# Two-layer modulated trunk with state-space and gated multi-head branches

A Trainium2 kernel in Tile, and a series of changes to it. Each change is traced through the code, then its result is given.

Each of the two layers normalises and modulates `x_t`, splits it into high and low float32r halves, and projects it with three matmuls per product. A state-space branch builds its block operators in `s5_prep`, scans chunk states in `st`, and passes `Ud` and `Yd` through DRAM. A head branch first makes convolved inputs, gates and values, then runs a second loop over heads for queries, keys, scores and the output gate. TensorE accumulates in PSUM, ScalarE and VectorE evacuate, and weights stream in by DMA from the sync queue. Most SBUF tiles share tag `m` of pool `mp` (37 slots) or tag `s` of pool `sp` (10 slots); tracked reads, writes and slot releases order the engines.

## The inputs

The reference program's inputs, by name, type and shape:

~~~text
x: float32 [1, 512, 1024]
c: float32 [1, 1024]
norm_gain: float32 [2, 1024]
w_mod: float32 [2, 1024, 3072]
b_mod: float32 [2, 3072]
w_in: float32 [2, 1024, 5120]
ssm_lambda_re: float32 [2, 64, 64]
ssm_lambda_im: float32 [2, 64, 64]
ssm_log_dt: float32 [2, 64]
ssm_b_re: float32 [2, 64, 64, 16]
ssm_b_im: float32 [2, 64, 64, 16]
ssm_c_re: float32 [2, 64, 16, 64]
ssm_c_im: float32 [2, 64, 16, 64]
ssm_d: float32 [2, 1024]
ssm_w_glu: float32 [2, 1024, 1024]
ssm_b_glu: float32 [2, 1024]
ssm_out_gain: float32 [2, 1024]
m_conv_w: float32 [2, 4, 1024]
m_conv_b: float32 [2, 1024]
m_wq: float32 [2, 4, 256, 256]
m_wk: float32 [2, 4, 256, 256]
m_wv: float32 [2, 4, 256, 256]
m_w_gates: float32 [2, 3072, 8]
m_b_igate: float32 [2, 4]
m_b_fgate: float32 [2, 4]
m_norm_gain: float32 [2, 1024]
m_skip: float32 [2, 1024]
w_out: float32 [2, 2048, 1024]
final_gain: float32 [1024]
~~~

## The kernel

This version passes the check below.

~~~python
import math
from contextlib import ExitStack
import concourse.bass as bass
import concourse.tile as tile
from concourse import mybir
from concourse._compat import with_exitstack
from concourse.masks import make_identity
F32 = mybir.dt.float32
F32R = mybir.dt.float32r
I32 = mybir.dt.int32
AF = mybir.ActivationFunctionType
ALU = mybir.AluOpType
PSUM = bass.MemoryType.PSUM
DRAM = bass.MemoryType.DRAM
P = 128
D = 1024
T = 512
KT = D // P
NL = 2
H = 4
DH = 256
G = 64
NS = 64
CG = 16
LCH = 8
NCH = T // LCH
EPS = 1e-6
_VEC = [("norm_gain", 8), ("b_mod", 24), ("b_glu", 8), ("out_gain", 8), ("conv_w", 32),
        ("conv_b", 8), ("m_gain", 8), ("skip", 8), ("final_gain", 8)]
VO = {}
_o = 0
for _n, _w in _VEC:
    VO[_n] = _o
    _o += _w
NV = _o
NM = 37
NSS = 10
@with_exitstack
def hybrid_trunk(ctx: ExitStack, tc: tile.TileContext, xT, c_col, vecs, w_mod, w_in, w_glu, w_out,
                 wqkv, wqkvT, wg, gb, s5p, s5b, s5c, s5d, outT, dbg=None):
    nc = tc.nc
    V, S, PE, GP, SY = nc.vector, nc.scalar, nc.tensor, nc.gpsimd, nc.sync
    const = ctx.enter_context(tc.tile_pool(name="const", bufs=1))
    mp = ctx.enter_context(tc.tile_pool(name="mp", bufs=NM))
    sp = ctx.enter_context(tc.tile_pool(name="sp", bufs=NSS))
    big = ctx.enter_context(tc.tile_pool(name="big", bufs=1))
    small = ctx.enter_context(tc.tile_pool(name="small", bufs=2))
    pp = ctx.enter_context(tc.tile_pool(name="pp", bufs=3, space=PSUM))
    pq = ctx.enter_context(tc.tile_pool(name="pq", bufs=4, space=PSUM))
    pg = ctx.enter_context(tc.tile_pool(name="pg", bufs=1, space=PSUM))
    dr = ctx.enter_context(tc.tile_pool(name="dr", bufs=1, space=DRAM))
    def mt(shape, dt=F32, name="m"):
        return mp.tile(shape, dt, tag="m", name=name)
    def st_(shape, dt=F32, name="s"):
        return sp.tile(shape, dt, tag="s", name=name)
    def ptile(shape, name="q"):
        return pq.tile(shape, F32, tag="q", name=name)
    def r32(ap):
        return ap.bitcast(F32)
    def split(hi, lo, src, scale=None, bias=None):
        S.activation(out=hi, in_=src, func=AF.Copy)
        V.tensor_tensor(out=lo, in0=src, in1=r32(hi), op=ALU.subtract)
    def rsqrt(out, x, shape):
        y = out
        V.tensor_scalar(out=y.bitcast(I32), in0=x.bitcast(I32), scalar1=-0.5,
                        scalar2=1597463007.0, op0=ALU.mult, op1=ALU.add)
        t = small.tile(shape, F32, tag="rs_t", name="rs_t")
        for _ in range(3):
            V.tensor_tensor(out=t, in0=y, in1=y, op=ALU.mult)
            V.scalar_tensor_tensor(out=t, in0=t, scalar=-0.5, in1=x, op0=ALU.mult, op1=ALU.mult)
            V.scalar_tensor_tensor(out=y, in0=t, scalar=1.5, in1=y, op0=ALU.add, op1=ALU.mult)
    ident = const.tile([P, P], F32, name="ident")
    make_identity(nc, ident)
    zeros = const.tile([P, T], F32, name="zeros")
    V.memset(zeros, 0.0)
    ones = const.tile([P, 2], F32, name="ones")
    V.memset(ones, 1.0)
    inv_d = const.tile([P, 1], F32, name="inv_d")
    V.memset(inv_d, 1.0 / D)
    sgn = const.tile([P, 1], F32, name="sgn")
    V.memset(sgn[0:64], -1.0)
    V.memset(sgn[64:128], 1.0)
    maskneg = const.tile([P, P], F32, name="maskneg")
    V.memset(maskneg, 0.0)
    GP.affine_select(out=maskneg, in_=maskneg, pattern=[[1, P]], base=0, channel_multiplier=-1,
                     compare_op=ALU.is_ge, fill=-1e30)
    onehot = const.tile([H, H, P], F32, name="onehot")
    V.tensor_copy(out=onehot, in_=ident[0:H, 0:H].unsqueeze(2).to_broadcast([H, H, P]))
    vec = const.tile([P, NL, NV], F32, name="vec")
    SY.dma_start(out=vec, in_=vecs.rearrange("l p v -> p l v"))
    ccol = const.tile([P, KT], F32, name="ccol")
    SY.dma_start(out=ccol, in_=c_col)
    gbt = const.tile([H, NL, 2], F32, name="gbt")
    SY.dma_start(out=gbt, in_=gb.rearrange("l h t -> h l t"))
    spar = const.tile([P, NL, 3, G], F32, name="spar")
    SY.dma_start(out=spar, in_=s5p.rearrange("l p t g -> p l t g"))
    def vcol(l, name, i):
        o = VO[name] + i
        return vec[:, l, o:o + 1]
    sc_t = const.tile([P, KT], F32, name="sc_t")
    S.activation(out=sc_t, in_=ccol, func=AF.Tanh, scale=0.5)
    silc = const.tile([P, KT], F32, name="silc")
    V.scalar_tensor_tensor(out=silc, in0=sc_t, scalar=1.0, in1=ccol, op0=ALU.add, op1=ALU.mult)
    V.tensor_scalar(out=silc, in0=silc, scalar1=0.5, scalar2=None, op0=ALU.mult)
    hb_glu = const.tile([P, NL, KT], F32, name="hb_glu")
    hskip = const.tile([P, NL, KT], F32, name="hskip")
    hgain = const.tile([P, NL, KT], F32, name="hgain")
    for dst, nm in ((hb_glu, "b_glu"), (hskip, "skip"), (hgain, "out_gain")):
        V.tensor_scalar(out=dst, in0=vec[:, :, VO[nm]:VO[nm] + KT], scalar1=0.5, scalar2=None,
                        op0=ALU.mult)
    Bp = [dr.tile([P, G, P], F32, name=f"Bp{l}") for l in range(NL)]
    Cp = [dr.tile([P, G, P], F32, name=f"Cp{l}") for l in range(NL)]
    Dp = [dr.tile([P, G, P], F32, name=f"Dp{l}") for l in range(NL)]
    K2 = [dr.tile([CG, G, 2 * LCH - 1, CG], F32, name=f"K2{l}") for l in range(NL)]
    Ud = [dr.tile([LCH, D, NCH], F32, name=f"Ud{l}") for l in range(NL)]
    Yd = [dr.tile([LCH, D, NCH], F32, name=f"Yd{l}") for l in range(NL)]
    X1 = dr.tile([D, T], F32, name="X1")
    a8r = const.tile([P, NL, 2, 32], F32, name="a8r")
    a8i = const.tile([P, NL, 2, 32], F32, name="a8i")
    def s5_params(l):
        cnt = [0]
        def w_(shape=(P, G)):
            cnt[0] += 1
            return small.tile(list(shape), F32, tag=f"par{cnt[0]}", bufs=1, name=f"par{cnt[0]}")
        pw_ = mt([P, 2, G, 8], name="pw")
        tw = mt([P, 2, G, 8], name="tw")
        t0 = w_((P, 2, G))
        lre, lim, ldt = spar[:, l, 0], spar[:, l, 1], spar[:, l, 2]
        dt, mag, ph, n, sn, cs, ar, ai = (w_() for _ in range(8))
        S.activation(out=dt, in_=ldt, func=AF.Exp)
        V.tensor_tensor(out=mag, in0=lre, in1=dt, op=ALU.mult)
        S.activation(out=mag, in_=mag, func=AF.Exp)
        V.tensor_tensor(out=ph, in0=lim, in1=dt, op=ALU.mult)
        magic = 1.5 * 2.0 ** 23
        V.tensor_scalar(out=n, in0=ph, scalar1=1.0 / (2 * math.pi), scalar2=magic,
                        op0=ALU.mult, op1=ALU.add)
        V.tensor_scalar(out=n, in0=n, scalar1=magic, scalar2=None, op0=ALU.subtract)
        c1 = 6.28125
        c2 = math.floor((2 * math.pi - c1) * 2 ** 22) / 2 ** 22
        c3 = 2 * math.pi - c1 - c2
        for cc in (c1, c2, c3):
            V.scalar_tensor_tensor(out=ph, in0=n, scalar=-cc, in1=ph, op0=ALU.mult, op1=ALU.add)
        V.tensor_scalar(out=ph, in0=ph, scalar1=0.5, scalar2=None, op0=ALU.mult)
        S.activation(out=cs, in_=ph, func=AF.Abs)
        V.tensor_scalar(out=cs, in0=cs, scalar1=-1.0, scalar2=math.pi / 2, op0=ALU.mult, op1=ALU.add)
        S.activation(out=sn, in_=ph, func=AF.Sin)
        S.activation(out=cs, in_=cs, func=AF.Sin)
        V.tensor_tensor(out=ai, in0=sn, in1=cs, op=ALU.mult)
        V.scalar_tensor_tensor(out=ai, in0=ai, scalar=2.0, in1=mag, op0=ALU.mult, op1=ALU.mult)
        V.tensor_tensor(out=sn, in0=sn, in1=sn, op=ALU.mult)
        V.tensor_scalar(out=sn, in0=sn, scalar1=-2.0, scalar2=1.0, op0=ALU.mult, op1=ALU.add)
        V.tensor_tensor(out=ar, in0=sn, in1=mag, op=ALU.mult)
        pr, pi = pw_[:, 0], pw_[:, 1]
        V.memset(pr[:, :, 0], 1.0)
        V.memset(pi[:, :, 0], 0.0)
        V.tensor_copy(out=pr[:, :, 1], in_=ar)
        V.tensor_copy(out=pi[:, :, 1], in_=ai)
        u = st_([P, G, 8], name="pu")
        def cmul(orr, oi, xr, xi, yr, yi, uu):
            V.tensor_tensor(out=orr, in0=xr, in1=yr, op=ALU.mult)
            V.tensor_tensor(out=uu, in0=xi, in1=yi, op=ALU.mult)
            V.tensor_tensor(out=orr, in0=orr, in1=uu, op=ALU.subtract)
            V.tensor_tensor(out=oi, in0=xr, in1=yi, op=ALU.mult)
            V.tensor_tensor(out=uu, in0=xi, in1=yr, op=ALU.mult)
            V.tensor_tensor(out=oi, in0=oi, in1=uu, op=ALU.add)
        for k, w in ((1, 1), (2, 2), (4, 3)):
            shp = [P, G, w]
            o = slice(k + 1, k + 1 + w)
            i = slice(1, 1 + w)
            cmul(pr[:, :, o], pi[:, :, o], pr[:, :, i], pi[:, :, i],
                 pr[:, :, k:k + 1].to_broadcast(shp), pi[:, :, k:k + 1].to_broadcast(shp), u[:, :, 0:w])
        e8r, e8i = w_(), w_()
        cmul(e8r, e8i, pr[:, :, 4], pi[:, :, 4], pr[:, :, 4], pi[:, :, 4], u[:, :, 0])
        for g2 in range(2):
            ps = slice(64 * g2, 64 * g2 + 64)
            gs = slice(32 * g2, 32 * g2 + 32)
            for r in range(2):
                V.tensor_copy(out=a8r[ps, l, r, :], in_=e8r[ps, gs])
                V.tensor_scalar(out=a8i[ps, l, r, :], in0=e8i[ps, gs],
                                scalar1=(-1.0, 1.0)[r], scalar2=None, op0=ALU.mult)
        den, t, am, cr, ci = (w_() for _ in range(5))
        V.tensor_tensor(out=den, in0=lre, in1=lre, op=ALU.mult)
        V.tensor_tensor(out=t, in0=lim, in1=lim, op=ALU.mult)
        V.tensor_tensor(out=den, in0=den, in1=t, op=ALU.add)
        V.reciprocal(out=den, in_=den)
        V.tensor_scalar(out=am, in0=ar, scalar1=-1.0, scalar2=None, op0=ALU.add)
        V.tensor_tensor(out=cr, in0=am, in1=lre, op=ALU.mult)
        V.tensor_tensor(out=t, in0=ai, in1=lim, op=ALU.mult)
        V.tensor_tensor(out=cr, in0=cr, in1=t, op=ALU.add)
        V.tensor_tensor(out=cr, in0=cr, in1=den, op=ALU.mult)
        V.tensor_tensor(out=ci, in0=ai, in1=lre, op=ALU.mult)
        V.tensor_tensor(out=t, in0=am, in1=lim, op=ALU.mult)
        V.tensor_tensor(out=ci, in0=ci, in1=t, op=ALU.subtract)
        V.tensor_tensor(out=ci, in0=ci, in1=den, op=ALU.mult)
        wr, wi = st_([P, G, 8], name="wr"), st_([P, G, 8], name="wi")
        def arrange(o1, o2, xr, xi):
            V.tensor_copy(out=o1[0:64], in_=xr[0:64])
            V.tensor_scalar(out=o1[64:128], in0=xi[64:128], scalar1=-1.0, scalar2=None, op0=ALU.mult)
            V.tensor_scalar(out=o2[0:64], in0=xi[0:64], scalar1=-1.0, scalar2=None, op0=ALU.mult)
            V.tensor_scalar(out=o2[64:128], in0=xr[64:128], scalar1=-1.0, scalar2=None, op0=ALU.mult)
        arrange(t0[:, 0], t0[:, 1], cr, ci)
        c1r, c1i = w_(), w_()
        cmul(c1r, c1i, cr, ci, ar, ai, u[:, :, 0])
        shp = [P, G, 8]
        cmul(wr, wi, pr, pi, c1r.unsqueeze(2).to_broadcast(shp), c1i.unsqueeze(2).to_broadcast(shp), u)
        arrange(tw[:, 0], tw[:, 1], wr, wi)
        V.tensor_scalar(out=pi, in0=pi, scalar1=sgn, scalar2=None, op0=ALU.mult)
        return pw_, t0, tw
    def zero_k2(l):
        z = zeros[0:CG, 0:(LCH - 1) * CG]
        SY.dma_start(out=K2[l][:, :, 0:LCH - 1, :].rearrange("c g k d -> c g (k d)"),
                     in_=z.unsqueeze(1).to_broadcast([CG, G, (LCH - 1) * CG]))
    GB = 8
    def s5_prep(l):
        pw_, t0, tw = s5_params(l)
        kt = mt([P, G, CG], name="kt")
        for b in range(G // GB):
            gs = slice(b * GB, b * GB + GB)
            bt_in = st_([P, 2, GB, CG], name="bt_in")
            SY.dma_start(out=bt_in, in_=s5b[l, :, :, gs, :])
            ct_in = st_([P, 2, GB, CG], name="ct_in")
            SY.dma_start(out=ct_in, in_=s5c[l, :, :, gs, :])
            shp = [P, GB, LCH, CG]
            bt = mt(shp, name="bt")
            bu = mt(shp, name="bu")
            def pw(tl, i):
                return tl[:, i, gs, :].unsqueeze(3).to_broadcast(shp)
            def par(tl, i):
                return tl[:, i].unsqueeze(2).to_broadcast(shp)
            def pc(i):
                return t0[:, i, gs].unsqueeze(2).to_broadcast([P, GB, CG])
            V.tensor_tensor(out=bt, in0=pw(pw_, 0), in1=par(bt_in, 0), op=ALU.mult)
            V.tensor_tensor(out=bu, in0=pw(pw_, 1), in1=par(bt_in, 1), op=ALU.mult)
            V.tensor_tensor(out=bt, in0=bt, in1=bu, op=ALU.add)
            c0 = small.tile([P, GB, CG], F32, tag="c0", name="c0")
            c0u = small.tile([P, GB, CG], F32, tag="c0u", name="c0u")
            GP.tensor_tensor(out=c0, in0=pc(0), in1=ct_in[:, 0], op=ALU.mult)
            GP.tensor_tensor(out=c0u, in0=pc(1), in1=ct_in[:, 1], op=ALU.mult)
            GP.tensor_tensor(out=c0, in0=c0, in1=c0u, op=ALU.add)
            cc = mt(shp, name="cc")
            cu = mt(shp, name="cu")
            GP.tensor_tensor(out=cc, in0=pw(tw, 0), in1=par(ct_in, 0), op=ALU.mult)
            GP.tensor_tensor(out=cu, in0=pw(tw, 1), in1=par(ct_in, 1), op=ALU.mult)
            GP.tensor_tensor(out=cc, in0=cc, in1=cu, op=ALU.add)
            SY.dma_start(out=Cp[l][:, gs, :], in_=cc.rearrange("p g k c -> p g (k c)"))
            kps = ptile([P, GB, CG], "kps")
            for g in range(GB):
                PE.matmul(kps[:, g, :], lhsT=bt[:, g].rearrange("p k c -> p (k c)"),
                          rhs=c0[:, g, :], start=True, stop=True)
            S.activation(out=kt[:, gs, :], in_=kps, func=AF.Copy)
            bp = mt([P, GB, P], name="bp")
            for hf in range(2):
                tp = ptile([P, 4, P], "tp")
                for g in range(4):
                    PE.transpose(tp[:, g, :], bt[:, 4 * hf + g].rearrange("p k c -> p (k c)"), ident)
                S.activation(out=bp[:, 4 * hf:4 * hf + 4, :], in_=tp, func=AF.Copy)
            SY.dma_start(out=Bp[l][:, gs, :], in_=bp)
            yield
        dd = small.tile([CG, G], F32, tag="dd", name="dd")
        SY.dma_start(out=dd, in_=s5d[l])
        ddg = mt([CG, G, CG], name="ddg")
        V.tensor_tensor(out=ddg, in0=dd.unsqueeze(2).to_broadcast([CG, G, CG]),
                        in1=ident[0:CG, 0:CG].unsqueeze(1).to_broadcast([CG, G, CG]), op=ALU.mult)
        V.tensor_tensor(out=kt[0:CG], in0=kt[0:CG], in1=ddg, op=ALU.add)
        for tau in range(LCH):
            SY.dma_start(out=K2[l][:, :, LCH - 1 + tau, :], in_=kt[tau * CG:(tau + 1) * CG])
        for u in range(LCH):
            SY.dma_start(out=Dp[l][u * CG:(u + 1) * CG],
                         in_=K2[l][:, :, u:u + LCH, :].rearrange("c g k d -> c g (k d)"))
        yield
    modc = const.tile([P, NL, 24], F32, name="modc")
    def mod_part(l, part):
        acc = mt([P, D], name="macc")
        for k in range(KT):
            wt = mt([P, D], name="wmod")
            SY.dma_start(out=wt, in_=w_mod[l, k * P:(k + 1) * P, part * D:(part + 1) * D])
            if k == 0:
                V.tensor_scalar(out=acc, in0=wt, scalar1=silc[:, 0:1], scalar2=None, op0=ALU.mult)
            else:
                V.scalar_tensor_tensor(out=acc, in0=wt, scalar=silc[:, k:k + 1], in1=acc,
                                       op0=ALU.mult, op1=ALU.add)
        ps = ptile([P, KT], "mps")
        for m in range(KT):
            PE.matmul(ps[:, m:m + 1], lhsT=acc[:, m * P:(m + 1) * P], rhs=ones[:, 0:1],
                      start=True, stop=True)
        o = VO["b_mod"] + part * KT
        V.tensor_tensor(out=modc[:, l, part * KT:(part + 1) * KT], in0=ps, in1=vec[:, l, o:o + KT],
                        op=ALU.add)
        if part == 1:
            g = VO["norm_gain"]
            V.scalar_tensor_tensor(out=modc[:, l, 8:16], in0=modc[:, l, 8:16], scalar=1.0,
                                   in1=vec[:, l, g:g + 8], op0=ALU.add, op1=ALU.mult)
    def rstd_rows(acc, eps, mul=1.0):
        ss = ptile([P, 4], "ss")
        for j in range(4):
            PE.matmul(ss[:, j:j + 1], lhsT=acc[:, j * P:(j + 1) * P], rhs=inv_d, start=True, stop=True)
        xs = small.tile([P, 4], F32, tag="ss_x", name="ss_x")
        V.tensor_scalar(out=xs, in0=ss, scalar1=eps, scalar2=None, op0=ALU.add)
        rs = small.tile([P, 4], F32, tag="ss_r", name="ss_r")
        rsqrt(rs, xs, [P, 4])
        row = ptile([P, T], "row")
        for j in range(4):
            PE.matmul(row[:, j * P:(j + 1) * P], lhsT=rs[:, j:j + 1].to_broadcast([P, P]), rhs=ident,
                      start=True, stop=True)
        return row
    def sumsq(acc, x, first):
        if first:
            S.activation(out=acc, in_=x, func=AF.Square)
        else:
            q = st_([P, T], name="sq")
            S.activation(out=q, in_=x, func=AF.Square)
            GP.tensor_tensor(out=acc, in0=acc, in1=q, op=ALU.add)
    def load_w(src, name):
        raw = mt([P, KT, P], name="wr_" + name)
        SY.dma_start(out=raw, in_=src.rearrange("(k p) n -> p k n", p=P))
        hi = mt([P, KT, P], F32R, name="wh_" + name)
        lo = mt([P, KT, P], F32R, name="wl_" + name)
        split(hi, lo, raw)
        return hi, lo
    def mm3(ps, w, a, first, last):
        PE.matmul(ps, lhsT=w[0], rhs=a[0], start=first, stop=False)
        PE.matmul(ps, lhsT=w[0], rhs=a[1], start=False, stop=False)
        PE.matmul(ps, lhsT=w[1], rhs=a[0], start=False, stop=last)
    def proj(ps, w, acts, first=True, last=True):
        for k in range(KT):
            mm3(ps, (w[0][:, k, :], w[1][:, k, :]), acts[k], first and k == 0, last and k == KT - 1)
    def pair_tiles(dt, name):
        return [mt([P, 2, T], dt, name=f"{name}{i}") for i in range(4)]
    def acts_of(hi, lo):
        return [(hi[k // 2][:, k % 2, :], lo[k // 2][:, k % 2, :]) for k in range(KT)]
    x_t = pair_tiles(F32, "x")
    for i in range(4):
        SY.dma_start(out=x_t[i], in_=xT[i * 256:(i + 1) * 256].rearrange("(k p) n -> p k n", p=P))
    mod_part(0, 1)
    mod_part(0, 0)
    acc0 = st_([P, T], name="acc_x")
    for k in range(KT):
        sumsq(acc0, x_t[k // 2][:, k % 2, :], k == 0)
    xrow = rstd_rows(acc0, EPS)
    for l in range(NL):
        zero_k2(l)
    def step(gen, n=1):
        for _ in range(n):
            next(gen, None)
    preps = [s5_prep(l) for l in range(NL)]
    for l in range(NL):
        prep = preps[l]
        hh = pair_tiles(F32R, "hh")
        hl = pair_tiles(F32R, "hl")
        for i in range(4):
            for j in range(2):
                k = 2 * i + j
                V.tensor_tensor(out=x_t[i][:, j], in0=x_t[i][:, j], in1=xrow, op=ALU.mult)
                V.tensor_scalar(out=x_t[i][:, j], in0=x_t[i][:, j], scalar1=modc[:, l, 8 + k:9 + k],
                                scalar2=modc[:, l, k:k + 1], op0=ALU.mult, op1=ALU.add)
                split(hh[i][:, j], hl[i][:, j], x_t[i][:, j])
        hact = acts_of(hh, hl)
        if l == 0:
            step(prep, 1)
        for m in range(KT):
            w = load_w(w_in[l, :, m * P:(m + 1) * P], "si")
            ps = pp.tile([P, T], F32, tag="p", name="ps_si")
            proj(ps, w, hact)
            ut = st_([P, LCH, NCH], name="ut")
            S.activation(out=ut, in_=ps.rearrange("p (n s) -> p s n", s=LCH), func=AF.Copy)
            SY.dma_start(out=Ud[l][:, m * P:(m + 1) * P, :].rearrange("s c n -> c s n"), in_=ut)
            if l == 0:
                step(prep, 1)
        step(prep, 20)
        ub = []
        for b in range(4):
            u = mt([P, 16, NCH], name="ub")
            for tau in range(LCH):
                SY.dma_start(out=u[tau * CG:(tau + 1) * CG],
                             in_=Ud[l][LCH - 1 - tau, b * 256:(b + 1) * 256, :]
                             .rearrange("(g c) n -> c g n", c=CG))
            ub.append(u)
        st = big.tile([P, NCH, 2, 32], F32, tag="st", name="st")
        V.memset(st[:, 0], 0.0)
        for b in range(G // GB):
            gs = slice(b * GB, b * GB + GB)
            bw = mt([P, GB, P], name="bw")
            SY.dma_start(out=bw, in_=Bp[l][:, gs, :])
            vps = ptile([P, GB, NCH], "vps")
            for g in range(GB):
                gg = b * GB + g
                PE.matmul(vps[:, g, :], lhsT=bw[:, g, :], rhs=ub[gg // 16][:, gg % 16, :],
                          start=True, stop=True)
            g2, p0 = divmod(b * GB, 32)
            for r in range(2):
                S.activation(out=st[64 * g2:64 * g2 + 64, 1:NCH, r, p0:p0 + GB],
                             in_=vps[64 * r:64 * r + 64, :, 0:NCH - 1].rearrange("p g n -> p n g"),
                             func=AF.Copy)
        for n in range(1, NCH):
            ta = small.tile([P, 2, 32], F32, tag="sc_a", name="sc_a")
            tb = small.tile([P, 2, 32], F32, tag="sc_b", name="sc_b")
            V.tensor_tensor(out=ta, in0=a8r[:, l], in1=st[:, n - 1], op=ALU.mult)
            V.tensor_tensor(out=tb, in0=a8i[:, l], in1=st[:, n - 1, ::-1, :], op=ALU.mult)
            V.tensor_tensor(out=ta, in0=ta, in1=st[:, n], op=ALU.add)
            V.tensor_tensor(out=st[:, n], in0=ta, in1=tb, op=ALU.add)
        wgt = mt([P, 24, 8], name="wgt")
        SY.dma_start(out=wgt, in_=wg[l])
        V.tensor_scalar(out=wgt[:, 8:16], in0=wgt[:, 8:16], scalar1=1.0 / 16, scalar2=None, op0=ALU.mult)
        gm = pg.tile([P, 16, 8], F32, tag="g", name="gm")
        for t3 in range(3):
            for h in range(H):
                wT = mt([P, 2, DH], name="wT")
                if t3 < 2:
                    pass
                if t3 == 0:
                    wT2 = mt([P, 2, DH], name="wT2")
                    SY.dma_start(out=wT2, in_=wqkvT[l, 1, h].rearrange("(e p) d -> p e d", p=P))
                    SY.dma_start(out=wT, in_=wqkvT[l, 0, h].rearrange("(e p) d -> p e d", p=P))
                    for dtl in range(2):
                        n = 0
                        for ti, ww in ((0, wT), (1, wT2)):
                            for e in range(2):
                                PE.matmul(gm[:, 2 * h + dtl, :], lhsT=ww[:, e, dtl * P:(dtl + 1) * P],
                                          rhs=wgt[:, ti * 8 + 2 * h + e, :], start=n == 0, stop=n == 3)
                                n += 1
                elif t3 == 2:
                    SY.dma_start(out=wT, in_=wqkvT[l, 2, h].rearrange("(e p) d -> p e d", p=P))
                    for dtl in range(2):
                        for e in range(2):
                            PE.matmul(gm[:, 8 + 2 * h + dtl, :], lhsT=wT[:, e, dtl * P:(dtl + 1) * P],
                                      rhs=wgt[:, 16 + 2 * h + e, :], start=e == 0, stop=e == 1)
        gmf = small.tile([P, 16, 8], F32, tag="gmf", name="gmf")
        V.tensor_scalar(out=gmf[:, 0:8], in0=gm[:, 0:8], scalar1=0.5, scalar2=None, op0=ALU.mult)
        V.tensor_copy(out=gmf[:, 8:16], in_=gm[:, 8:16])
        gl = [mt([P, 8, P], F32R, name=f"gl{i}") for i in range(2)]
        for i in range(2):
            for j in range(2):
                V.tensor_copy(out=gl[i][:, 4 * j:4 * j + 4], in_=zeros.rearrange("p (a b) -> p a b", a=4))
            src = gmf[:, 8 * i:8 * i + 8]
            for j in range(2):
                V.tensor_copy(out=gl[i][:, :, 32 * j:32 * j + 4], in_=src[:, :, 4 * j:4 * j + 4])
                V.tensor_tensor(out=gl[i][:, :, 64 + 32 * j:68 + 32 * j], in0=src[:, :, 4 * j:4 * j + 4],
                                in1=r32(gl[i][:, :, 32 * j:32 * j + 4]), op=ALU.subtract)
        gps = pg.tile([P, T], F32, tag="g", name="gps")
        xc = pair_tiles(F32, "xc")
        vv = []
        for h in range(H):
            xm = mt([P, 2, T], name="xm")
            for j in range(2):
                m = 2 * h + j
                w = load_w(w_in[l, :, 2 * D + m * P:2 * D + (m + 1) * P], "mi")
                ps = pp.tile([P, T], F32, tag="p", name="ps_mi")
                proj(ps, w, hact)
                S.activation(out=xm[:, j], in_=ps, func=AF.Copy)
                cv = st_([P, T], name="cv")
                V.tensor_scalar(out=cv, in0=xm[:, j], scalar1=vcol(l, "conv_w", 3 * 8 + m),
                                scalar2=vcol(l, "conv_b", m), op0=ALU.mult, op1=ALU.add)
                for tap in range(3):
                    sh = 3 - tap
                    V.scalar_tensor_tensor(out=cv[:, sh:], in0=xm[:, j, 0:T - sh],
                                           scalar=vcol(l, "conv_w", tap * 8 + m), in1=cv[:, sh:],
                                           op0=ALU.mult, op1=ALU.add)
                th = st_([P, T], name="cth")
                S.activation(out=th, in_=cv, func=AF.Tanh, scale=0.5)
                V.scalar_tensor_tensor(out=xc[h][:, j], in0=th, scalar=1.0, in1=cv, op0=ALU.add, op1=ALU.mult)
            xmh = mt([P, 2, T], F32R, name="xmh")
            xml = mt([P, 2, T], F32R, name="xml")
            split(xmh, xml, xm)
            xch = mt([P, 2, T], F32R, name="xch")
            xcl = mt([P, 2, T], F32R, name="xcl")
            split(xch, xcl, xc[h])
            for j in range(2):
                m = 2 * h + j
                for s_, (a, b_) in enumerate(((xch, xcl), (xmh, xml))):
                    for t_, ap in enumerate((a, b_)):
                        PE.matmul(gps, lhsT=gl[s_][:, m, :], rhs=ap[:, j, :],
                                  start=(m == 0 and s_ == 0 and t_ == 0),
                                  stop=(m == 7 and s_ == 1 and t_ == 1))
            wv = st_([P, 2, DH], name="wv")
            SY.dma_start(out=wv, in_=wqkv[l, 2, h].rearrange("(k p) e -> p k e", p=P))
            wvh = st_([P, 2, DH], F32R, name="wvh")
            wvl = st_([P, 2, DH], F32R, name="wvl")
            split(wvh, wvl, wv)
            vh = mt([P, 4, 258], F32R, name="vh")
            vl = mt([P, 4, 258], F32R, name="vl")
            V.tensor_copy(out=vh[:, :, 256:257], in_=ones[:, 0:1].unsqueeze(1).to_broadcast([P, 4, 1]))
            V.tensor_copy(out=vh[:, :, 257:258], in_=zeros[:, 0:1].unsqueeze(1).to_broadcast([P, 4, 1]))
            V.tensor_copy(out=vl[:, :, 256:258], in_=zeros[:, 0:2].unsqueeze(1).to_broadcast([P, 4, 2]))
            for t2 in range(2):
                vps = ptile([P, 2, DH], "vv")
                for tt in range(2):
                    i = 2 * t2 + tt
                    for j in range(2):
                        ts = slice(i * P, (i + 1) * P)
                        mm3(vps[:, tt, :], (xmh[:, j, ts], xml[:, j, ts]), (wvh[:, j], wvl[:, j]),
                            j == 0, j == 1)
                S.activation(out=vh[:, 2 * t2:2 * t2 + 2, 0:256], in_=vps, func=AF.Copy)
                V.tensor_tensor(out=vl[:, 2 * t2:2 * t2 + 2, 0:256], in0=vps,
                                in1=r32(vh[:, 2 * t2:2 * t2 + 2, 0:256]), op=ALU.subtract)
            vv.append((vh, vl))
        def row(name):
            return st_([H, T], name="row_" + name)
        gi, gf, lf, la = row("i"), row("f"), row("lf"), row("la")
        mm_, bb = row("m"), row("b")
        S.activation(out=gi, in_=gps[64:64 + H], func=AF.Identity, bias=gbt[:, l, 0:1])
        S.activation(out=gf, in_=gps[96:96 + H], func=AF.Identity, bias=gbt[:, l, 1:2])
        V.tensor_tensor(out=gi, in0=gps[0:H], in1=gi, op=ALU.add)
        V.tensor_tensor(out=gf, in0=gps[32:32 + H], in1=gf, op=ALU.add)
        S.activation(out=la, in_=gf, func=AF.Abs)
        S.activation(out=la, in_=la, func=AF.Exp, scale=-1.0)
        S.activation(out=la, in_=la, func=AF.Ln, bias=1.0)
        V.scalar_tensor_tensor(out=lf, in0=gf, scalar=0.0, in1=la, op0=ALU.min, op1=ALU.subtract)
        V.tensor_tensor_scan(out=mm_, data0=lf, data1=gi, initial=0.0, op0=ALU.add, op1=ALU.max)
        V.tensor_tensor_scan(out=bb, data0=lf, data1=zeros[0:H, 0:T], initial=0.0, op0=ALU.add, op1=ALU.add)
        V.tensor_tensor(out=gi, in0=gi, in1=bb, op=ALU.subtract)
        V.tensor_tensor(out=bb, in0=bb, in1=mm_, op=ALU.subtract)
        cps = ptile([P, 2, 4, H], "cps")
        for q_, src in enumerate((gi, mm_)):
            for j in range(4):
                PE.transpose(cps[:, q_, j, :], src[:, j * P:(j + 1) * P], ident[0:H, 0:H])
        rcol = small.tile([P, 4, H], F32, tag="rcol", name="rcol")
        V.tensor_copy(out=rcol, in_=cps[:, 0])
        ecol = small.tile([P, 4, H], F32, tag="ecol", name="ecol")
        S.activation(out=ecol, in_=cps[:, 1], func=AF.Exp, scale=-1.0)
        for h in range(H):
            xch = mt([P, 2, T], F32R, name="xch2")
            xcl = mt([P, 2, T], F32R, name="xcl2")
            split(xch, xcl, xc[h])
            qk = []
            for t_ in range(2):
                wq = st_([P, 2, DH], name="wq")
                SY.dma_start(out=wq, in_=wqkv[l, t_, h].rearrange("(k p) e -> p k e", p=P))
                wqh = st_([P, 2, DH], F32R, name="wqh")
                wql = st_([P, 2, DH], F32R, name="wql")
                split(wqh, wql, wq)
                qh = mt([P, 2, T], F32R, name="qh")
                ql = mt([P, 2, T], F32R, name="ql")
                sc = (0.5, 1.0 / 32)[t_]
                for e in range(2):
                    ps = ptile([P, T], "qps")
                    es = slice(e * P, (e + 1) * P)
                    for k in range(2):
                        mm3(ps, (wqh[:, k, es], wql[:, k, es]), (xch[:, k], xcl[:, k]), k == 0, k == 1)
                    S.activation(out=qh[:, e], in_=ps, func=AF.Copy, scale=sc)
                    V.scalar_tensor_tensor(out=ql[:, e], in0=ps, scalar=sc, in1=r32(qh[:, e]),
                                           op0=ALU.mult, op1=ALU.subtract)
                qk.append((qh, ql))
            (qh, ql), (kh, kl) = qk
            for j in range(2):
                S.activation(out=xc[h][:, j], in_=xc[h][:, j], func=AF.Copy,
                             scale=hskip[:, l, 2 * h + j:2 * h + j + 1])
            sgo = mt([P, 4, DH], name="sgo")
            wo = []
            for kh2 in range(2):
                raw = mt([P, 4, DH], name="wo_r")
                SY.dma_start(out=raw, in_=w_in[l, kh2 * 512:(kh2 + 1) * 512,
                                              3 * D + h * DH:3 * D + (h + 1) * DH]
                             .rearrange("(k p) n -> p k n", p=P))
                whi = mt([P, 4, DH], F32R, name="wo_h")
                wlo = mt([P, 4, DH], F32R, name="wo_l")
                split(whi, wlo, raw)
                wo.append((whi, wlo))
            for t2 in range(2):
                ps = pp.tile([P, 2, DH], F32, tag="p", name="ps_o")
                for tt in range(2):
                    i = 2 * t2 + tt
                    ts = slice(i * P, (i + 1) * P)
                    for k in range(KT):
                        a = (hact[k][0][:, ts], hact[k][1][:, ts])
                        b_ = (wo[k // 4][0][:, k % 4, :], wo[k // 4][1][:, k % 4, :])
                        mm3(ps[:, tt, :], a, b_, k == 0, k == KT - 1)
                S.activation(out=sgo[:, 2 * t2:2 * t2 + 2, :], in_=ps, func=AF.Tanh, scale=0.5)
            rps = ptile([P, T], "rps")
            PE.matmul(rps, lhsT=onehot[:, h, :], rhs=bb, start=True, stop=True)
            pa_h = mt([P, 1024], F32R, name="pa_h")
            pa_l = mt([P, 1024], F32R, name="pa_l")
            pb_h = st_([P, 256], F32R, name="pb_h")
            pb_l = st_([P, 256], F32R, name="pb_l")
            place = [(pa_h, pa_l, 0), (pa_h, pa_l, 512), (pb_h, pb_l, 0), (pa_h, pa_l, 896)]
            pt = []
            for i in range(4):
                n = T - i * P
                dt_ = st_([P, n], name="dt_")
                V.tensor_tensor(out=dt_[:, 0:P], in0=rps[:, i * P:(i + 1) * P], in1=maskneg, op=ALU.add)
                S.activation(out=dt_[:, 0:P], in_=dt_[:, 0:P], func=AF.Exp, bias=rcol[:, i, h:h + 1])
                if n > P:
                    S.activation(out=dt_[:, P:n], in_=rps[:, (i + 1) * P:T], func=AF.Exp,
                                 bias=rcol[:, i, h:h + 1])
                sps = ptile([P, n], "sps")
                for e in range(2):
                    ks = slice(i * P, (i + 1) * P)
                    mm3(sps, (kh[:, e, ks], kl[:, e, ks]), (qh[:, e, i * P:], ql[:, e, i * P:]), e == 0, e == 1)
                V.tensor_tensor(out=dt_, in0=sps, in1=dt_, op=ALU.mult)
                ph_, pl_, o = place[i]
                split(ph_[:, o:o + n], pl_[:, o:o + n], dt_)
                pt.append((ph_, pl_, o))
            vh, vl = vv[h]
            hs = mt([P, 4, DH], name="hs")
            mv = small.tile([P, 4, 2], F32, tag="mv", name="mv")
            rc = small.tile([P, 4], F32, tag="rc", name="rc")
            for j in range(4):
                ps = ptile([P, 258], "pv")
                for i in range(j + 1):
                    ph_, pl_, o = pt[i]
                    cs_ = slice(o + (j - i) * P, o + (j - i + 1) * P)
                    mm3(ps, (ph_[:, cs_], pl_[:, cs_]), (vh[:, i, :], vl[:, i, :]), i == 0, i == j)
                S.activation(out=rc[:, j:j + 1], in_=ps[:, 256:257], func=AF.Abs)
                V.scalar_tensor_tensor(out=hs[:, j], in0=sgo[:, j], scalar=1.0, in1=ps[:, 0:256],
                                       op0=ALU.add, op1=ALU.mult)
                bs = small.tile([P, 6], F32, tag="bs", name="bs")
                V.bn_stats(out=bs, in_=hs[:, j])
                V.bn_aggr(out=mv[:, j], in_=bs)
            V.tensor_tensor(out=rc, in0=rc, in1=ecol[:, :, h], op=ALU.max)
            V.reciprocal(out=rc, in_=rc)
            var = small.tile([P, 4], F32, tag="var", name="var")
            V.tensor_tensor(out=var, in0=rc, in1=rc, op=ALU.mult)
            V.tensor_tensor(out=var, in0=var, in1=mv[:, :, 1], op=ALU.mult)
            V.tensor_scalar(out=var, in0=var, scalar1=4 * EPS, scalar2=None, op0=ALU.add)
            rs = small.tile([P, 4], F32, tag="ln_r", name="ln_r")
            rsqrt(rs, var, [P, 4])
            V.tensor_tensor(out=rs, in0=rs, in1=rc, op=ALU.mult)
            for j in range(4):
                V.tensor_scalar(out=hs[:, j], in0=hs[:, j], scalar1=mv[:, j, 0:1], scalar2=rs[:, j:j + 1],
                                op0=ALU.subtract, op1=ALU.mult)
            for e in range(2):
                tp = ptile([P, T], "htp")
                for j in range(4):
                    PE.transpose(tp[:, j * P:(j + 1) * P], hs[:, j, e * P:(e + 1) * P], ident)
                m = 2 * h + e
                V.scalar_tensor_tensor(out=xc[h][:, e], in0=tp, scalar=vcol(l, "m_gain", m), in1=xc[h][:, e],
                                       op0=ALU.mult, op1=ALU.add)
        for b in range(4):
            yt = mt([P, 16, NCH], name="yt")
            for hf in range(2):
                g0 = b * 16 + hf * GB
                gs = slice(g0, g0 + GB)
                cw = mt([P, GB, P], name="cw")
                SY.dma_start(out=cw, in_=Cp[l][:, gs, :])
                dw = mt([P, GB, P], name="dw")
                SY.dma_start(out=dw, in_=Dp[l][:, gs, :])
                g2, p0 = divmod(g0, 32)
                sc = st_([P, GB, NCH], name="sc")
                for r in range(2):
                    src = st[64 * g2:64 * g2 + 64, :, r, p0:p0 + GB].rearrange("p n g -> p g n")
                    if r == 0:
                        V.tensor_copy(out=sc[64 * r:64 * r + 64], in_=src)
                    else:
                        S.activation(out=sc[64 * r:64 * r + 64], in_=src, func=AF.Copy)
                yps = ptile([P, GB, NCH], "yps")
                for g in range(GB):
                    PE.matmul(yps[:, g, :], lhsT=dw[:, g, :], rhs=ub[b][:, hf * GB + g, :],
                              start=True, stop=False)
                    PE.matmul(yps[:, g, :], lhsT=cw[:, g, :], rhs=sc[:, g, :], start=False, stop=True)
                q = st_([P, GB, NCH], name="gq")
                S.activation(out=q, in_=yps, func=AF.Square)
                V.scalar_tensor_tensor(out=q, in0=q, scalar=1.0 / 0.044715, in1=yps, op0=ALU.add, op1=ALU.mult)
                S.activation(out=q, in_=q, func=AF.Tanh, scale=math.sqrt(2 / math.pi) * 0.044715)
                V.scalar_tensor_tensor(out=yt[:, hf * GB:(hf + 1) * GB, :], in0=q, scalar=1.0, in1=yps,
                                       op0=ALU.add, op1=ALU.mult)
            for j in range(LCH):
                SY.dma_start(out=Yd[l][j, b * 256:(b + 1) * 256, :].rearrange("(g c) n -> c g n", c=CG),
                             in_=yt[j * CG:(j + 1) * CG])
        y2 = []
        yh = pair_tiles(F32R, "yh")
        yl = pair_tiles(F32R, "yl")
        for i in range(4):
            y = mt([P, 2, LCH, NCH], name="y2")
            for e in range(2):
                SY.dma_start(out=y[:, e], in_=Yd[l][:, (2 * i + e) * P:(2 * i + e + 1) * P, :].rearrange("j c n -> c j n"))
            y2.append(y)
            for e in range(2):
                src = y[:, e].rearrange("p j n -> p n j")
                split(yh[i][:, e].rearrange("p (n j) -> p n j", j=LCH),
                      yl[i][:, e].rearrange("p (n j) -> p n j", j=LCH), src)
        yact = acts_of(yh, yl)
        accy = st_([P, T], name="acc_y")
        for m in range(KT):
            w = load_w(w_glu[l, :, m * P:(m + 1) * P], "gl")
            ps = pp.tile([P, T], F32, tag="p", name="ps_gl")
            proj(ps, w, yact)
            th = st_([P, T], name="gth")
            S.activation(out=th, in_=ps, func=AF.Tanh, scale=0.25, bias=hb_glu[:, l, m:m + 1])
            yv = y2[m // 2][:, m % 2].rearrange("p j n -> p n j")
            V.scalar_tensor_tensor(out=yv, in0=th.rearrange("p (n j) -> p n j", j=LCH), scalar=1.0, in1=yv,
                                   op0=ALU.add, op1=ALU.mult)
            if m == 0:
                S.activation(out=accy.rearrange("p (n j) -> p n j", j=LCH), in_=yv, func=AF.Square)
            else:
                q = st_([P, T], name="sq")
                S.activation(out=q.rearrange("p (n j) -> p n j", j=LCH), in_=yv, func=AF.Square)
                GP.tensor_tensor(out=accy, in0=accy, in1=q, op=ALU.add)
        if l == 0:
            mod_part(0, 2)
        mh = pair_tiles(F32R, "mh")
        ml = pair_tiles(F32R, "ml")
        for m in range(KT):
            w = load_w(w_in[l, :, 4 * D + m * P:4 * D + (m + 1) * P], "mg")
            ps = pp.tile([P, T], F32, tag="p", name="ps_mg")
            proj(ps, w, hact)
            th = st_([P, T], name="mth")
            S.activation(out=th, in_=ps, func=AF.Tanh, scale=0.5)
            V.scalar_tensor_tensor(out=th, in0=th, scalar=1.0, in1=ps, op0=ALU.add, op1=ALU.mult)
            i, e = m // 2, m % 2
            V.scalar_tensor_tensor(out=th, in0=th, scalar=0.5, in1=xc[i][:, e], op0=ALU.mult, op1=ALU.mult)
            split(mh[i][:, e], ml[i][:, e], th)
            if m == 0:
                yrow_ps = rstd_rows(accy, 16 * EPS)
                yrow = st_([P, T], name="yrow")
                S.activation(out=yrow, in_=yrow_ps, func=AF.Copy)
            if l + 1 < NL:
                step(preps[l + 1], 1)
        sh_ = pair_tiles(F32R, "sh")
        sl_ = pair_tiles(F32R, "sl")
        for m in range(KT):
            w = load_w(w_in[l, :, D + m * P:D + (m + 1) * P], "sg")
            ps = pp.tile([P, T], F32, tag="p", name="ps_sg")
            proj(ps, w, hact)
            th = st_([P, T], name="sth")
            S.activation(out=th, in_=ps, func=AF.Tanh, scale=0.5)
            V.scalar_tensor_tensor(out=th, in0=th, scalar=1.0, in1=ps, op0=ALU.add, op1=ALU.mult)
            i, e = m // 2, m % 2
            yv = y2[i][:, e].rearrange("p j n -> p n j")
            V.scalar_tensor_tensor(out=th.rearrange("p (n j) -> p n j", j=LCH),
                                   in0=th.rearrange("p (n j) -> p n j", j=LCH),
                                   scalar=hgain[:, l, m:m + 1], in1=yv, op0=ALU.mult, op1=ALU.mult)
            GP.tensor_tensor(out=th, in0=th, in1=yrow, op=ALU.mult)
            split(sh_[i][:, e], sl_[i][:, e], th)
        if l + 1 < NL:
            step(preps[l + 1], 20)
            mod_part(l + 1, 1)
            mod_part(l + 1, 0)
            mod_part(l + 1, 2)
        mact = acts_of(mh, ml)
        sact = acts_of(sh_, sl_)
        nx = pair_tiles(F32, "nx")
        accx = st_([P, T], name="acc_x")
        xsrc = xT if l == 0 else X1
        for m in range(KT):
            wm = load_w(w_out[l, D:2 * D, m * P:(m + 1) * P], "om")
            ws = load_w(w_out[l, 0:D, m * P:(m + 1) * P], "os")
            ps = pp.tile([P, T], F32, tag="p", name="ps_out")
            proj(ps, wm, mact, True, False)
            proj(ps, ws, sact, False, True)
            xo = st_([P, T], name="xo")
            SY.dma_start(out=xo, in_=xsrc[m * P:(m + 1) * P, :])
            i, e = m // 2, m % 2
            V.scalar_tensor_tensor(out=nx[i][:, e], in0=ps, scalar=modc[:, l, 16 + m:17 + m], in1=xo,
                                   op0=ALU.mult, op1=ALU.add)
            if l + 1 < NL:
                SY.dma_start(out=X1[m * P:(m + 1) * P, :], in_=nx[i][:, e])
            sumsq(accx, nx[i][:, e], m == 0)
        xrow = rstd_rows(accx, EPS)
        x_t = nx
    for i in range(4):
        for j in range(2):
            k = 2 * i + j
            o = VO["final_gain"] + k
            V.scalar_tensor_tensor(out=x_t[i][:, j], in0=x_t[i][:, j], scalar=vec[:, 0, o:o + 1], in1=xrow,
                                   op0=ALU.mult, op1=ALU.mult)
        SY.dma_start(out=outT[i * 256:(i + 1) * 256].rearrange("(k p) n -> p k n", p=P), in_=x_t[i])
def _layout(inputs):
    import numpy as np
    f = {k: np.asarray(v) for k, v in inputs.items()}
    def cols(a):
        return np.swapaxes(a.reshape(a.shape[0], -1, P), 1, 2)
    def dup(a):
        t = np.swapaxes(a, 1, 2)
        return np.concatenate([t, t], axis=1)
    cw = f["m_conv_w"].reshape(NL, -1)
    fg = np.stack([f["final_gain"]] * NL)
    vecs = np.concatenate([cols(f[n]) for n in ("norm_gain", "b_mod", "ssm_b_glu", "ssm_out_gain")]
                          + [cols(cw), cols(f["m_conv_b"]), cols(f["m_norm_gain"]), cols(f["m_skip"]), cols(fg)],
                          axis=2)
    ldt = np.broadcast_to(f["ssm_log_dt"][:, None, :], (NL, 2 * NS, G))
    s5p = np.stack([dup(f["ssm_lambda_re"]), dup(f["ssm_lambda_im"]), ldt], axis=2)
    br, bi = (np.transpose(f[n], (0, 2, 1, 3)) for n in ("ssm_b_re", "ssm_b_im"))
    cr, ci = (np.transpose(f[n], (0, 3, 1, 2)) for n in ("ssm_c_re", "ssm_c_im"))
    s5b = np.stack([np.concatenate([br, bi], 1), np.concatenate([bi, br], 1)], axis=2)
    s5c = np.stack([np.concatenate([cr, cr], 1), np.concatenate([ci, ci], 1)], axis=2)
    wqkv = np.stack([f["m_wq"], f["m_wk"], f["m_wv"]], axis=1)
    return {
        "xT": f["x"][0].T,
        "c_col": f["c"].reshape(KT, P).T,
        "vecs": vecs,
        "w_mod": f["w_mod"],
        "w_in": f["w_in"],
        "w_glu": f["ssm_w_glu"],
        "w_out": f["w_out"],
        "wqkv": wqkv,
        "wqkvT": np.swapaxes(wqkv, 3, 4),
        "wg": np.transpose(f["m_w_gates"].reshape(NL, 24, P, 8), (0, 2, 1, 3)),
        "gb": np.stack([f["m_b_igate"], f["m_b_fgate"]], axis=2),
        "s5p": s5p,
        "s5b": s5b,
        "s5c": s5c,
        "s5d": np.swapaxes(f["ssm_d"].reshape(NL, G, CG), 1, 2),
    }
_INS = ["xT", "c_col", "vecs", "w_mod", "w_in", "w_glu", "w_out", "wqkv", "wqkvT", "wg", "gb",
        "s5p", "s5b", "s5c", "s5d"]
def kernel(**inputs):
    import numpy as np
    import concourse.bacc as _bacc
    import concourse.tile as _tile
    from concourse.bass_utils import run_bass_kernel_spmd as _run
    laid = _layout(inputs)
    nc = _bacc.Bacc("TRN2", target_bir_lowering=False, num_devices=1)
    arrays, args = {}, []
    for name in _INS:
        a = np.ascontiguousarray(laid[name])
        arrays[f"in_{name}_dram"] = a
        args.append(nc.dram_tensor(f"in_{name}_dram", a.shape, mybir.dt.from_np(a.dtype),
                                   kind="ExternalInput").ap())
    args.append(nc.dram_tensor("out_0_dram", (D, T), F32, kind="ExternalOutput").ap())
    with _tile.TileContext(nc) as tc:
        hybrid_trunk(tc, *args)
    r = _run(nc, [arrays], core_ids=[0])
    return np.ascontiguousarray(r.results[0]["out_0_dram"].T)[None]
~~~

## The check

Each version is built for the chip and then run in the instruction-level simulator with its race detector on. The run must end, and the outputs must be finite and agree with the reference within bounds. A version can fail by a data race (a PSUM bank conflict among them), a semaphore race, a deadlock, NaN or inf, wrong values, a read of memory that it has not written, or a refusal by the build. The simulator fills memory that was never written with NaN and refuses most reads of bytes that still belong to an earlier tile. Tile gives a tile its slot at its first write; tiles of one tag take their slots in the order in which the code first writes them, while other ready work may be reordered; a deadlock over slots is found when the kernel is built.

## Change 1, to the kernel above

~~~diff
--- before.py
+++ after.py
@@ -33,7 +33,8 @@
     VO[_n] = _o
     _o += _w
 NV = _o
-NM = 37
+NM = 28
+NW = 9
 NSS = 10
 @with_exitstack
 def hybrid_trunk(ctx: ExitStack, tc: tile.TileContext, xT, c_col, vecs, w_mod, w_in, w_glu, w_out,
@@ -42,6 +43,7 @@
     V, S, PE, GP, SY = nc.vector, nc.scalar, nc.tensor, nc.gpsimd, nc.sync
     const = ctx.enter_context(tc.tile_pool(name="const", bufs=1))
     mp = ctx.enter_context(tc.tile_pool(name="mp", bufs=NM))
+    wp = ctx.enter_context(tc.tile_pool(name="wp", bufs=NW))
     sp = ctx.enter_context(tc.tile_pool(name="sp", bufs=NSS))
     big = ctx.enter_context(tc.tile_pool(name="big", bufs=1))
     small = ctx.enter_context(tc.tile_pool(name="small", bufs=2))
~~~

The change lowers `NM` from 37 to 28, adds `NW = 9`, and opens a pool `wp` with nine buffers from which no function takes a tile. Two things are to be checked: whether 28 slots of tag `m` hold every tile live at once in the second head loop, `wo_h` and `wo_l` included, and whether the pool `wp` builds when no tile is requested from it.

When the second head loop starts, `hh`, `hl`, `ub` and `xc` hold four `m` slots each, and `vh` and `vl` hold eight more: 24 of 28, all read later. In head 0 the tiles `qh`, `ql`, `kh`, `kl` pass through the other four; the `sps` matmuls that read them last need no `m` tile. The `wo` tiles come next. `raw`, `whi`, `wlo` enter, the first `raw` leaves after `split`, and the second `raw` and `whi` bring the count to 28.

The second `wlo` needs a 29th slot. The second `raw` stays for the subtract that writes this `wlo`, and the second `whi` and the first pair stay for `ps_o`. Both `tt` halves of `ps` lie in one bank, where a `start` clears the accumulate bits of the whole bank (the Trainium skill, PSUM — Partial Sum Buffer), and are kept in code order. So `tt = 1` reads the first pair only after `tt = 0` has read the missing `wlo` from `k = 4` on. The circle closes.

`wp` has no tag and no tile: it reserves nothing and supplies no slot.

Verdict: it deadlocks.

Result: the version deadlocked.

~~~text
DeadlockException: Deadlock detected!
Tile st_6354 (needed by I-6355, InstMemset from kernel.py::381) is waiting for a slot of tag 'st' (without tag= or offset=, a tile's tag is its name) of pool 'big' (bufs=1); all of that tag's slots are held by st_1102.
Tile wo_l_2339 (needed by I-2341, InstTensorTensor from kernel.py::64) is waiting for a slot of tag 'm' of pool 'mp' (bufs=28); all of that tag's slots are held by hh0_268, hh1_269, hh2_270, hh3_271, hl0_272, hl1_273, hl2_274, hl3_275, ub_1066, ub_1075, ub_1084, ub_1093, vh_1791, vh_1929, vh_2067, vh_2205, vl_1792, vl_1930, vl_2068, vl_2206, wo_h_2332, wo_h_2338, wo_l_2333, wo_r_2336, xc0_1684, xc1_1685, xc2_1686, xc3_1687.
[cut]
~~~

## Change 2, to the kernel above

~~~diff
--- before.py
+++ after.py
@@ -33,7 +33,8 @@
     VO[_n] = _o
     _o += _w
 NV = _o
-NM = 37
+NM = 28
+NW = 9
 NSS = 10
 @with_exitstack
 def hybrid_trunk(ctx: ExitStack, tc: tile.TileContext, xT, c_col, vecs, w_mod, w_in, w_glu, w_out,
~~~

The change lowers `NM`, the buffer count of pool `mp`, from 37 to 28 and defines a constant `NW` that nothing reads. Two things are to be checked: whether `hh`, `hl`, `ub`, `xc`, `vv`, the q/k pairs and the `wo` tiles fit 28 slots, and whether the `mg` and `sg` loops' tiles fit them beside `load_w` and the stepped `s5_prep`.

Four tiles each of `hh`, `hl`, `ub`, `xc`, `vh` and `vl` hold 24 of the 28 slots during head 0 of the second head loop. The gate projections, the `yps` matmuls, the `m_gain` step and the `pv` matmuls still read them. The q/k pairs take the remaining four and give them up after the `sps` matmuls, which draw only on `pq` and `sp`.

The `wo` tiles then ask for six first writes: `raw`, `whi`, `wlo`, `raw`, `whi`, `wlo`. Only the first `raw` leaves in between. First `whi`, first `wlo`, second `raw` and second `whi` make 28, and the second `wlo` waits. The second `raw` is last read by the subtract into that `wlo`. The other three are freed by `ps_o`, whose `tt = 0` group reads the missing `wlo` at `k = 4`. The `tt = 1` group, last reader of the first pair, shares the bank and must follow. No slot can come free.

The `mg` and `sg` tiles and the layer 1 `s5_prep` tiles are first written after this `wlo` in tag `m`, so those loops are never reached.

Verdict: it deadlocks.

Result: the version deadlocked.

~~~text
DeadlockException: Deadlock detected!
Tile st_6351 (needed by I-6352, InstMemset from kernel.py::380) is waiting for a slot of tag 'st' (without tag= or offset=, a tile's tag is its name) of pool 'big' (bufs=1); all of that tag's slots are held by st_1099.
Tile wo_l_2336 (needed by I-2338, InstTensorTensor from kernel.py::63) is waiting for a slot of tag 'm' of pool 'mp' (bufs=28); all of that tag's slots are held by hh0_265, hh1_266, hh2_267, hh3_268, hl0_269, hl1_270, hl2_271, hl3_272, ub_1063, ub_1072, ub_1081, ub_1090, vh_1788, vh_1926, vh_2064, vh_2202, vl_1789, vl_1927, vl_2065, vl_2203, wo_h_2329, wo_h_2335, wo_l_2330, wo_r_2333, xc0_1681, xc1_1682, xc2_1683, xc3_1684.
[cut]
~~~

## Change 3, to the kernel above

~~~diff
--- before.py
+++ after.py
@@ -33,7 +33,8 @@
     VO[_n] = _o
     _o += _w
 NV = _o
-NM = 37
+NM = 28
+NW = 9
 NSS = 10
 @with_exitstack
 def hybrid_trunk(ctx: ExitStack, tc: tile.TileContext, xT, c_col, vecs, w_mod, w_in, w_glu, w_out,
@@ -42,6 +43,7 @@
     V, S, PE, GP, SY = nc.vector, nc.scalar, nc.tensor, nc.gpsimd, nc.sync
     const = ctx.enter_context(tc.tile_pool(name="const", bufs=1))
     mp = ctx.enter_context(tc.tile_pool(name="mp", bufs=NM))
+    wp = ctx.enter_context(tc.tile_pool(name="wp", bufs=NW))
     sp = ctx.enter_context(tc.tile_pool(name="sp", bufs=NSS))
     big = ctx.enter_context(tc.tile_pool(name="big", bufs=1))
     small = ctx.enter_context(tc.tile_pool(name="small", bufs=2))
@@ -51,6 +53,8 @@
     dr = ctx.enter_context(tc.tile_pool(name="dr", bufs=1, space=DRAM))
     def mt(shape, dt=F32, name="m"):
         return mp.tile(shape, dt, tag="m", name=name)
+    def wt_(shape, dt=F32, name="w"):
+        return wp.tile(shape, dt, tag="w", name=name)
     def st_(shape, dt=F32, name="s"):
         return sp.tile(shape, dt, tag="s", name=name)
     def ptile(shape, name="q"):
@@ -311,10 +315,10 @@
             S.activation(out=q, in_=x, func=AF.Square)
             GP.tensor_tensor(out=acc, in0=acc, in1=q, op=ALU.add)
     def load_w(src, name):
-        raw = mt([P, KT, P], name="wr_" + name)
+        raw = wt_([P, KT, P], name="wr_" + name)
         SY.dma_start(out=raw, in_=src.rearrange("(k p) n -> p k n", p=P))
-        hi = mt([P, KT, P], F32R, name="wh_" + name)
-        lo = mt([P, KT, P], F32R, name="wl_" + name)
+        hi = wt_([P, KT, P], F32R, name="wh_" + name)
+        lo = wt_([P, KT, P], F32R, name="wl_" + name)
         split(hi, lo, raw)
         return hi, lo
     def mm3(ps, w, a, first, last):
@@ -404,9 +408,9 @@
         gm = pg.tile([P, 16, 8], F32, tag="g", name="gm")
         for t3 in range(3):
             for h in range(H):
+                if t3 == 1:
+                    continue
                 wT = mt([P, 2, DH], name="wT")
-                if t3 < 2:
-                    pass
                 if t3 == 0:
                     wT2 = mt([P, 2, DH], name="wT2")
                     SY.dma_start(out=wT2, in_=wqkvT[l, 1, h].rearrange("(e p) d -> p e d", p=P))
@@ -547,12 +551,12 @@
             sgo = mt([P, 4, DH], name="sgo")
             wo = []
             for kh2 in range(2):
-                raw = mt([P, 4, DH], name="wo_r")
+                raw = wt_([P, 4, DH], name="wo_r")
                 SY.dma_start(out=raw, in_=w_in[l, kh2 * 512:(kh2 + 1) * 512,
                                               3 * D + h * DH:3 * D + (h + 1) * DH]
                              .rearrange("(k p) n -> p k n", p=P))
-                whi = mt([P, 4, DH], F32R, name="wo_h")
-                wlo = mt([P, 4, DH], F32R, name="wo_l")
+                whi = wt_([P, 4, DH], F32R, name="wo_h")
+                wlo = wt_([P, 4, DH], F32R, name="wo_l")
                 split(whi, wlo, raw)
                 wo.append((whi, wlo))
             for t2 in range(2):
~~~

The change cuts `mp` to 28 slots, moves the `load_w` and `wo` tiles into a nine-slot pool `wp`, and skips the `t3 == 1` pass before `wT` is requested. Two things are to be checked: whether the tiles left under tag `m` in the second head loop can all get slots in first-write order, and whether nine `w` slots cover both `wo` triples and the `load_w` triples around them.

In head 0 of the second head loop `hh`, `hl`, `ub`, `xc`, `vh` and `vl` hold 24 `m` slots, and `xch`, `xcl`, `qh`, `ql` make 28. `kh` waits, but the `t_ = 1` matmuls fill two `qps` tiles of `pq` without it; then `xch` and `xcl` leave and `kh`, `kl` enter. `sgo` waits for the scores. `rps` and three `sps` tiles fill `pq`; the first `sps` leaves when its product is in `dt_`, and the fourth enters. That takes seven of ten `s` slots (`row_b`, four `dt_`, `pb_h`, `pb_l`) and no `m` slot. The four q/k slots then pass to `sgo`, `pa_h`, `pa_l` and `hs`: 28 again. The skipped `wT` was never written and never held a slot. The first head loop at `h = 3` and the `mg` loop also reach 28; there `xch`, `xcl` and `gl` leave after the `gps` matmuls, and `bu` and `cu` after their adds, without a later `m` tile.

Tag `w` needs at most two triples together for `wo`, and again for `wm` with `ws`: six of nine. Every other `load_w` triple serves one `proj`. Each `raw` leaves after its `split`, and no reader of a `w` tile waits for a triple beyond its own pair, so earlier triples always release.

Verdict: it passes the check.

Result: the version passed the check.

## Change 4, on top of change 3

~~~diff
--- before.py
+++ after.py
@@ -555,8 +555,8 @@
                 SY.dma_start(out=raw, in_=w_in[l, kh2 * 512:(kh2 + 1) * 512,
                                               3 * D + h * DH:3 * D + (h + 1) * DH]
                              .rearrange("(k p) n -> p k n", p=P))
-                whi = wt_([P, 4, DH], F32R, name="wo_h")
-                wlo = wt_([P, 4, DH], F32R, name="wo_l")
+                whi = mt([P, 4, DH], F32R, name="wo_h")
+                wlo = mt([P, 4, DH], F32R, name="wo_l")
                 split(whi, wlo, raw)
                 wo.append((whi, wlo))
             for t2 in range(2):
~~~

The change takes `wo_h` and `wo_l` from pool `mp` again, leaving `wo_r` and the `load_w` tiles in `wp`. Two things are to be checked: whether 28 `m` slots hold the two `whi`/`wlo` pairs together with `hh`, `hl`, `ub`, `xc`, `vv` and the q/k tiles, and whether a slot that `whi` or `wlo` waits for is freed by work needing no later `m` tile.

`hh`, `hl`, `ub`, `xc`, `vh` and `vl` hold 24 `m` slots in head 0. `xch`, `xcl`, `qh`, `ql` fill 28; the `t_ = 1` matmuls into `qps` release the first two, and `kh`, `kl` follow. The next first writes are `wo_h`, `wo_l`, `wo_h`, `wo_l`. With q/k still held that would be 32, so the pairs must follow q/k; after q/k leave, 24 and four make exactly 28. Each `raw` sits in `wp`, two per head among nine slots, and costs `m` nothing.

The slots the pairs wait for belong to q/k, whose last readers are the `sps` matmuls. Those use `pq`, where each `sps` leaves once multiplied into `dt_`, and seven of ten `s` slots: `row_b`, four `dt_`, `pb_h`, `pb_l`. The splits into `pa_h` may stay pending meanwhile.

So q/k leave and both pairs enter. `ps_o` then fills two of three `pp` tiles, reading only `hact` and the pairs. Its last matmul frees four slots for `sgo`, `pa_h`, `pa_l` and `hs`, and no circle forms.

Verdict: it passes the check.

Result: the version passed the check.

## Change 5, to the kernel above

~~~diff
--- before.py
+++ after.py
@@ -33,7 +33,7 @@
     VO[_n] = _o
     _o += _w
 NV = _o
-NM = 37
+NM = 38
 NSS = 10
 @with_exitstack
 def hybrid_trunk(ctx: ExitStack, tc: tile.TileContext, xT, c_col, vecs, w_mod, w_in, w_glu, w_out,
~~~

The change raises `NM`, the buffer count of pool `mp`, from 37 to 38. Two things are to be checked: whether 38 slots of the largest `m` tile, the `[P, 4, 258]` `vh`, fit in a partition's usable SBUF beside `const`, `sp`, `big` and `small`, and whether tiles of tag `m` remain correctly ordered against earlier owners of their slots when the rotation has one more.

An `m` slot is 4 × 258 × 4 = 4128 bytes per partition, so 38 take 156864. Ten `s` slots of 2048 take 20480, and `st` takes 16384. `const`, each tile rounded up to 32 bytes, takes 9184: `zeros` and `onehot` 2048 each, `spar` 1536, `vec` 896, `ident`, `maskneg`, `a8r`, `a8i` 512 each, the rest 608. These four pools sum to 202912. The Trainium skill (SBUF — State Buffer) gives 224 KiB less 16 KiB of descriptor scratch, 212992 bytes, so no more than 10080 remain.

`small` is the last SBUF pool opened. Its `par` tiles take 4864, `c0` and `c0u` 2048, `gmf` 1024, `sc_a` and `sc_b` 1024, `dd` 512, `rcol` and `ecol` 256, and eight 32-byte tags at two buffers 512. That is 10240, more than what remains.

The order of `m` tiles does not depend on the count: a slot's new tile waits for the release of its earlier owner, with 38 slots as with 37. The build stops before that matters, because `small` cannot be placed.

Verdict: the build refuses it.

Result: the version was refused by the build.

~~~text
ValueError: Not enough space for pool "small" with 10 kb per partition, max_allocated=0 in MemoryType.SB. There was 9.6875 kb per partition left
  Pool allocated at kernel.py:47
  line 810, in kernel: hybrid_trunk(tc, *args)
~~~

## Change 6, to the kernel above

~~~diff
--- before.py
+++ after.py
@@ -33,8 +33,8 @@
     VO[_n] = _o
     _o += _w
 NV = _o
-NM = 37
-NSS = 10
+NM = 40
+NSS = 8
 @with_exitstack
 def hybrid_trunk(ctx: ExitStack, tc: tile.TileContext, xT, c_col, vecs, w_mod, w_in, w_glu, w_out,
                  wqkv, wqkvT, wg, gb, s5p, s5b, s5c, s5d, outT, dbg=None):
~~~

The change raises `NM` from 37 to 40 and lowers `NSS` from 10 to 8, giving pool `mp` three more buffers and pool `sp` two fewer. Two things are to be checked: whether 40 slots sized for `vh` and eight of tag `s` fit in usable SBUF with the other pools, and whether eight `s` slots serve the gate rows and `pb_h`, `pb_l` and `dt_` without deadlock.

Forty `m` slots of 4 × 258 × 4 = 4128 bytes per partition take 165120; eight `s` slots of 2048 take 16384. The exchange is not even: three `m` slots add 12384 bytes and two `s` slots give back 4096, a net 8288. `const` takes 9184 with each tile rounded up to 32 bytes, and `st` in `big` takes 64 × 2 × 32 × 4 = 16384. Together that is 207072. Usable SBUF is about 208 KiB (the Trainium skill, SBUF — State Buffer), so at most about 5900 bytes are left for `small`, the last SBUF pool opened.

`small` needs 10240: `par` tiles 4864, `c0` and `c0u` 2048, `gmf` 1024, `sc_a` and `sc_b` 1024, `dd` 512, `rcol` and `ecol` 256, and eight small tags 512. It does not fit, and the build refuses it.

For tag `s`, the gate rows are six tiles, and a head's `row_b`, four `dt_`, `pb_h` and `pb_l` are seven, so eight slots cover both. That does not help, since pool `small` has no room.

Verdict: the build refuses it.

Result: the version was refused by the build.

~~~text
ValueError: Not enough space for pool "small" with 10 kb per partition, max_allocated=0 in MemoryType.SB. There was 5.625 kb per partition left
  Pool allocated at kernel.py:47
  line 810, in kernel: hybrid_trunk(tc, *args)
~~~

## Change 7, on top of change 3

~~~diff
--- before.py
+++ after.py
@@ -551,7 +551,7 @@
             sgo = mt([P, 4, DH], name="sgo")
             wo = []
             for kh2 in range(2):
-                raw = wt_([P, 4, DH], name="wo_r")
+                raw = mt([P, 4, DH], name="wo_r")
                 SY.dma_start(out=raw, in_=w_in[l, kh2 * 512:(kh2 + 1) * 512,
                                               3 * D + h * DH:3 * D + (h + 1) * DH]
                              .rearrange("(k p) n -> p k n", p=P))
~~~

The change takes the raw output-gate weight tile `wo_r` from pool `mp`, while `wo_h` and `wo_l` stay in `wp`. Two things are to be checked: whether an `m` slot is free for each `raw` beside `hh`, `hl`, `ub`, `xc`, `vv` and the q/k tiles, and whether each `raw` is released after its `split` without needing an `m` tile first written later, such as `sgo` or `pa_h`.

Beside the 24 `m` slots of `hh`, `hl`, `ub`, `xc`, `vh` and `vl`, head 0 first writes `xch`, `xcl`, `qh`, `ql`, `kh`, `kl`, then two `raw`, `sgo`, `pa_h`, `pa_l`, `hs`. The `t_ = 1` matmuls into `qps` release `xch` and `xcl` for `kh` and `kl`: 28 held. The first `raw` waits for q/k. The `sps` matmuls read those last and need only `pq` tiles and seven of ten `s` slots (`row_b`, four `dt_`, `pb_h`, `pb_l`). Four `m` slots then come free, enough for both `raw` tiles.

A `raw` is read only by `split`, which writes `whi` and `wlo`. These are `w` tiles, four per head of nine slots, so the release needs neither `sgo` nor `pa_h`. `ps_o` then fills two of three `pp` tiles from `hact` and the pairs.

A later head's `raw` may wait in `split` for `w` slots that this head's pairs hold. `ps_o` frees them, and this head's `sgo`, `pa_h`, `pa_l` and `hs` precede that `raw` in tag `m`, so nothing waits backwards.

Verdict: it passes the check.

Result: the version passed the check.
